# A change to a kernel

A Trainium2 kernel in raw Bass. Each change is traced through the code before it is run; then its result is given, and at the end why.

## The inputs

From the reference program:

~~~python
D_MODEL = 1024
BATCH = 1
SEQ = 512
DEPTH = 1
N_META = 16
BLOCK_Q = 128
RMS_EPS = 1e-6
FOX_HEADS = 8
FOX_HEAD_DIM = 64
FOX_WIDTH = FOX_HEADS * FOX_HEAD_DIM
FORGET_BIAS_INIT = 3.0
MLA_HEADS = 8
MLA_Q_RANK = 384
MLA_KV_RANK = 256
MLA_NOPE_DIM = 64
MLA_ROPE_DIM = 32
MLA_QK_DIM = MLA_NOPE_DIM + MLA_ROPE_DIM
MLA_V_DIM = 64
MLA_WIDTH = MLA_HEADS * MLA_V_DIM
ROPE_THETA = 10000.0
MIX_WIDTH = FOX_WIDTH + MLA_WIDTH
IN_SPLITS = [FOX_WIDTH, FOX_WIDTH, FOX_WIDTH, FOX_HEADS, MLA_Q_RANK, MLA_KV_RANK, MLA_ROPE_DIM]
IN_OFFSETS = [sum(IN_SPLITS[:i + 1]) for i in range(len(IN_SPLITS) - 1)]
IN_COLS = sum(IN_SPLITS)
N_GROUPS = 4
EXPERTS_PER_GROUP = 8
N_EXPERTS = N_GROUPS * EXPERTS_PER_GROUP
TOP_K = 2
D_EXPERT = 256
kernel_name = "hymba_fox_mla_hier_moe"
_drawn_inputs = setup_inputs
def setup_inputs(seed: int = 0) -> dict:
    key = jax.random.key(seed)
    ks = jax.random.split(key, 24)
    f32 = jnp.float32
    def nrm(k, shape, scale):
        return jax.random.normal(k, shape, f32) * scale
    def gain(k, shape):
        return 1.0 + 0.02 * jax.random.normal(k, shape, f32)
    return {
        "x": nrm(ks[0], (BATCH, SEQ, D_MODEL), 1.0),
        "meta_tokens": nrm(ks[1], (N_META, D_MODEL), 1.0),
        "g_attn": gain(ks[2], (DEPTH, D_MODEL)),
        "w_in": nrm(ks[3], (DEPTH, D_MODEL, IN_COLS), D_MODEL ** -0.5),
        "b_f": FORGET_BIAS_INIT + 0.1 * jax.random.normal(ks[4], (DEPTH, FOX_HEADS), f32),
        "g_fox_q": gain(ks[5], (DEPTH, FOX_HEAD_DIM)),
        "g_fox_k": gain(ks[6], (DEPTH, FOX_HEAD_DIM)),
        "g_q_lat": gain(ks[7], (DEPTH, MLA_Q_RANK)),
        "w_uq": nrm(ks[8], (DEPTH, MLA_Q_RANK, MLA_HEADS * MLA_QK_DIM), MLA_Q_RANK ** -0.5),
        "g_kv_lat": gain(ks[9], (DEPTH, MLA_KV_RANK)),
        "w_ukv": nrm(ks[10], (DEPTH, MLA_KV_RANK, MLA_HEADS * (MLA_NOPE_DIM + MLA_V_DIM)), MLA_KV_RANK ** -0.5),
        "g_mla_q": gain(ks[11], (DEPTH, MLA_QK_DIM)),
        "g_mla_k": gain(ks[12], (DEPTH, MLA_QK_DIM)),
        "g_fox_out": gain(ks[13], (DEPTH, FOX_WIDTH)),
        "g_mla_out": gain(ks[14], (DEPTH, MLA_WIDTH)),
        "w_o": nrm(ks[15], (DEPTH, MIX_WIDTH, D_MODEL), MIX_WIDTH ** -0.5),
        "g_ffn": gain(ks[16], (DEPTH, D_MODEL)),
        "w_group": nrm(ks[17], (DEPTH, D_MODEL, N_GROUPS), D_MODEL ** -0.5),
        "b_group": nrm(ks[18], (DEPTH, N_GROUPS), 0.01),
        "w_expert": nrm(ks[19], (DEPTH, D_MODEL, N_EXPERTS), D_MODEL ** -0.5),
        "b_expert": nrm(ks[20], (DEPTH, N_EXPERTS), 0.01),
        "w1": nrm(ks[21], (DEPTH, N_EXPERTS, D_MODEL, D_EXPERT), D_MODEL ** -0.5),
        "w3": nrm(ks[22], (DEPTH, N_EXPERTS, D_MODEL, D_EXPERT), D_MODEL ** -0.5),
        "w2": nrm(ks[23], (DEPTH, N_EXPERTS, D_EXPERT, D_MODEL), D_EXPERT ** -0.5),
    }
def setup_inputs(seed=0):
    import zlib
    import numpy as np
    out = dict(_drawn_inputs(seed))
    spreads = {}
    factors = {'g_fox_q': 2.904,
     'g_fox_k': 3.538,
     'g_q_lat': 3.333,
     'g_kv_lat': 2.785,
     'g_mla_q': 3.109,
     'g_mla_k': 3.626,
     'g_fox_out': 2.803,
     'g_mla_out': 3.446,
     'g_ffn': 3.317,
     'b_group': 6.445,
     'b_expert': 4.269}
    for name, (base, spread) in spreads.items():
        noise = np.random.default_rng([zlib.crc32(name.encode()), seed]).standard_normal(out[name].shape)
        drawn = base * np.exp(spread * noise) if base else spread * noise
        out[name] = __import__('jax').numpy.asarray(drawn.astype(out[name].dtype))
    for name, factor in factors.items():
        out[name] = (out[name] * factor).astype(out[name].dtype)
    return out
~~~

## The kernel

This version passes the check below. Parts that the changes do not touch are left out, as marked.

~~~python
from contextlib import ExitStack
import concourse.bass as bass
from concourse import mybir
F32 = mybir.dt.float32
F32R = mybir.dt.float32r
BF16 = mybir.dt.bfloat16
I32 = mybir.dt.int32
U32 = mybir.dt.uint32
ALU = mybir.AluOpType
ACT = mybir.ActivationFunctionType
X = mybir.AxisListType.X
P = 128
# ... lines 13 to 16 left out
SEQ = 512
META = 16
L = SEQ + META
NT = SEQ // P
MT = NT
TOKEN_TILES = [MT] + list(range(NT))
DK = D // P
H = 8
HD = 64
FOX = H * HD
FOX_AUG = HD + 4
QR = 384
KVR = 256
ROPE = 32
HALF = ROPE // 2
NOPE = 64
MQK = NOPE + ROPE
MLA_AUG = MQK + 1
MLA = H * HD
QRK = QR // P
KVRK = KVR // P
QUP = H * MQK
KVUP = H * (NOPE + HD)
IN_COLS = 3 * FOX + H + QR + KVR + ROPE
NG = 4
EPG = 8
NE = NG * EPG
F = 256
FK = F // P
SLOTS = 64
RING = 6
HOLD = 4
FULL = NE // RING
REM = NE % RING
ROUTE = NG + NE
BLOCKS = {
    "ffcq": (3 * FOX, H + QR),
    "v": (2 * FOX, FOX),
    "k": (FOX, FOX),
    "q": (0, FOX),
# ... lines 57 to 62 stand in the diff
    return slice(t * P, t * P + rows(t))
def key_cols(t):
    return slice(0, META) if t == MT else slice(META + t * P, META + (t + 1) * P)
def block_cols(j):
    return slice(L - P, L) if j == MT else slice(j * P, (j + 1) * P)
def new_cols(j):
    return slice(NT * P, L) if j == MT else slice(j * P, (j + 1) * P)
def by_block(u):
    return u[0] in ("v", "ckv")
def unit_rows(u):
# ... lines 73 to 86 stand in the diff
    turns = [u for what, u in steps if what == "turn"]
    return units, steps, turns
def build(nc, a, out, slots=SLOTS):
    units, steps, turns = projection_plan()
    unit_no = {u: n for n, u in enumerate(units)}
    turn_no = {u: n for n, u in enumerate(turns)}
    by_act = lambda u: u[0] in ("k", "q")
    by_dve = lambda u: u[0] in ("ffcq", "ckv", "cum")
# ... lines 95 to 98 left out
    rooted = [("x", t) for t in TOKEN_TILES] + [u for u in units if u in headed or u in staged]
    root_no = {u: n for n, u in enumerate(rooted)}
    up_units = [("kv", t) for t in TOKEN_TILES] + [("uq", t) for t in range(NT)]
# ... lines 102 to 104 left out
    with ExitStack() as ctx:
        sem_names = {}
        def sem(name):
            sem_names[name] = ctx.enter_context(nc.semaphore(name))
            return sem_names[name]
        end = [ARENA]
        def place(name, shape, dt, offset):
            return nc.alloc_sbuf_tensor_at(name, shape, dt, offset=offset)
# ... lines 113 to 116 left out
        def new(name, shape, dt=F32):
            n = 1
            for s in shape[1:]:
                n *= s
            return place(name, shape, dt, region(n * (2 if dt == BF16 else 4)))
        SLOT = (2 * DK * F + FK * D) * 4
# ... lines 123 to 127 left out
        block_bytes = {b: DK * BLOCKS[b][1] * 4 for b in BLOCK_ORDER}
        w_at, at = {}, ring + HOLD * SLOT
        for b in reversed(BLOCK_ORDER):
            at -= block_bytes[b]
            w_at[b] = at
        at -= DK * L * 4
        u_lo_at = w_at["q"] - DK * L * 4
        for b in ("ffcq", "v", "k"):
            w_at[b] -= DK * L * 4
        narrow = H * (SEQ + L) * 2
        hi_at = {"ffcq": r_qk + D * 4, "v": r_qk + D * 4 + block_bytes["ffcq"], "k": ring,
                 "q": ring + narrow, "ckv": w_at["k"]}
        qTb = place("qTb", [MLA_AUG, H, SEQ], BF16, ring)
        kTb = place("kTb", [MLA_AUG, H, L], BF16, ring + H * SEQ * 2)
        assert at >= ring and ring + block_bytes["k"] <= w_at["v"]
        assert hi_at["q"] + block_bytes["q"] <= w_at["k"]
        w_in = {b: place(f"w_in_{b}", [P, DK, BLOCKS[b][1]], F32, w_at[b]) for b in BLOCK_ORDER}
        w_lo = {b: place(f"w_lo_{b}", [P, DK, BLOCKS[b][1]], F32R, w_at[b]) for b in BLOCK_ORDER}
        w_hi = {b: place(f"w_hi_{b}", [P, DK, BLOCKS[b][1]], F32R, hi_at[b]) for b in BLOCK_ORDER}
        uT_lo = place("uT_lo", [P, DK, L], F32R, u_lo_at)
        w_uq = place("w_uq", [P, QRK, QUP], F32, ring + 3 * SLOT)
        w_ukv = place("w_ukv", [P, KVRK, KVUP], F32, ring + 3 * SLOT + QRK * QUP * 4)
        past_up = ring + 3 * SLOT + QRK * QUP * 4 + KVRK * KVUP * 4
        rope_cs = place("rope_cs", [P, NT, ROPE], F32, past_up)
        rope_k = place("rope_k", [P, NT + 1, ROPE], F32, past_up + NT * ROPE * 4)
# ... lines 153 to 155 left out
        assert past_up + 6400 <= ring + 4 * SLOT
# ... lines 157 to 159 left out
        assert region((NT * P + L) * H * 4) == r_qk
        xm = place("xm", [META, D], F32, r_qk)
# ... lines 162 to 173 left out
        assert r_qk + 2 * SLOT <= r_moe
# ... lines 175 to 178 left out
        r_l = region((QRK * SEQ + KVRK * L) * 4)
        cqT = place("cqT", [P, QRK, SEQ], F32, r_l)
        ckvT = place("ckvT", [P, KVRK, L], F32, r_l + QRK * SEQ * 4)
        hsb = [place(f"hsb{b}", [P, F], F32, r_l + 1024 * b) for b in range(2)]
        sil = [place(f"sil{b}", [P, FK, slots], F32, r_l + 2048 + 512 * b) for b in range(2)]
        hT = [place(f"hT{b}", [P, FK, slots], F32, r_l + 3072 + 512 * b) for b in range(2)]
        ysb = place("ysb", [slots, D], F32, r_l + 4096)
        w_ob = place("w_ob", [P, DK - WO_A, D], F32, r_l)
        zero_i = place("zero_i", [P, P], I32, r_l)
        iota_i = place("iota_i", [P, slots], I32, r_l + P * 4)
        r_p = region(9216)
        scale_x = [place(f"scale_x{b}", [P, P], F32, r_p + 6144 + 512 * b) for b in range(2)]
        sq = [place(f"sq{b}", [P, QUP], F32, r_p + 3072 * b) for b in range(2)]
        rope_g = place("rope_g", [P, H, ROPE], F32, r_p + 6144)
        rope_t = place("rope_t", [P, 4, H, HALF], F32, r_p + 7168)
        ST = H * MLA_AUG * 4
        r_s = region(2 * ST)
        probT = [place(f"probT{b}", [P, 3, 512], F32, r_p + 6144 * b) for b in range(2)]
        sums_s = [place(f"sums_s{b}", [P, SEQ], F32, ring + narrow + SEQ * 4 * b) for b in range(2)]
        assert r_p + 12288 <= r_s + 2 * ST and narrow + 2 * SEQ * 4 <= SLOT
        scrap = place("scrap", [P, D], F32, r_s)
# ... lines 200 to 205 stand in the diff
        r_tri = region(2 * P * 4)
        tri = place("tri", [P, P], F32, r_tri)
        ones = place("ones", [P, P], F32, r_tri + P * 4)
        tok_hot = place("tok_hot", [P, NT, 2, NE], F32, r_tri)
        causal = new("causal", [P, P], BF16)
        last_rows = new("last_rows", [P, 1])
        identb = new("identb", [P, P], BF16)
        before = new("before", [P, P], BF16)
        onesb = new("onesb", [P, P], BF16)
        g_attn = new("g_attn_c", [P, DK])
        g_ffn = new("g_ffn_c", [P, DK])
        g_ffn_r = new("g_ffn_r", [P, DK])
        g_mix = new("g_mix_c", [P, DK])
        g_ql = new("g_ql_c", [P, QRK])
# ... lines 220 to 222 left out
        gr_q = new("gr_q", [P, ROPE])
        gr_k = new("gr_k", [P, ROPE])
# ... lines 225 to 229 left out
        kr = new("kr", [P, NT + 1, ROPE])
        r_kr = region((NT + 1) * ROPE * 4)
        krr = place("krr", [P, NT + 1, ROPE], F32, r_kr)
# ... lines 233 to 240 left out
        junk = new("junk", [P, ROPE])
        b_route = new("b_route", [P, ROUTE])
        late_end = [r_p]
        def late_new(name, shape, dt=F32):
# ... lines 245 to 248 left out
            assert late_end[0] <= r_s
# ... lines 250 to 281 left out
        assert end[0] <= 229344
        ps = ctx.enter_context(nc.psum_tensor("ps", [P, 8, 512], F32))
# ... lines 284 to 288 left out
        consts_in, masks_made, vecs_made = sem("consts_in"), sem("masks_made"), sem("vecs_made")
        ident_made, early_in, late_in = sem("ident_made"), sem("early_in"), sem("late_in")
        eps_made, dve_gf = sem("eps_made"), sem("dve_gf")
        x_in = [sem(f"x_in{t}") for t in range(NT + 1)]
        win_in = {b: sem(f"win_in_{b}") for b in BLOCK_ORDER}
        wup_in, route_in = sem("wup_in"), sem("route_in")
        act_step, dve_step, pool_step = sem("act_step"), sem("dve_step"), sem("pool_step")
        roots_made, scale_made = sem("roots_made"), sem("scale_made")
# ... lines 297 to 302 stand in the diff
                                                    sem("logf_made"))
        up_done, up_squares, up_sums, up_roots = sem("up_done"), sem("up_squares"), sem("up_sums"), sem("up_roots")
        up_vals, up_staged, up_turned, up_out = sem("up_vals"), sem("up_staged"), sem("up_turned"), sem("up_out")
        narrowed, max_scored, maxed = sem("narrowed"), sem("max_scored"), sem("maxed")
        row_turned, row_out = sem("row_turned"), sem("row_out")
        scored, exped, pv_done, o_done = sem("scored"), sem("exped"), sem("pv_done"), sem("o_done")
# ... lines 309 to 341 left out
        w_in_v = a["w_in"][0].rearrange("(k p) n -> p k n", p=P)
# ... lines 343 to 356 left out
        KEY_BLOCKS = [(0, 0, 0), (1, 1, 0), (MT, 1, SEQ + META - P), (2, 2, 0), (3, 2, SEQ + META - 2 * P)]
        BANK_WIDTH = [SEQ, SEQ + META - P + META, 2 * (SEQ + META) - 5 * P]
        def first_query(j):
            return SEQ - META if j == MT else max(0, j * P - META)
        MAX_ORDER = [3, 2, 1, 0]
        def query_keys(i):
            return META + P * (i + 1)
        def max_scores(i):
# ... lines 365 to 367 left out
            bank, c0 = {2: (4, META), 1: (5, 0), 0: (5, query_keys(1))}[i]
# ... lines 369 to 398 left out
        def turned_x(j):
            r = rows(TOKEN_TILES[j])
            b0 = 4 + 2 * (j % 2)
            return ps[:, b0:b0 + 2, 0:DK // 2 * r].rearrange("p q (k n) -> p q k n", n=r)
        def halves_x(tile, j):
            return tile[:, :, key_cols(TOKEN_TILES[j])].rearrange("p (q k) n -> p q k n", q=2)
        def unit_emptied(eng, n):
            of_act = lambda u: u[0] == "v"
            if of_act(units[n]):
                eng.wait_ge(v_copied, sum(of_act(u) for u in units[:n + 1]))
            else:
                eng.wait_ge(unit_freed, sum(not of_act(u) for u in units[:n + 1]))
# ... lines 411 to 413 left out
        def _(sp):
            sp.dma_start(xm[:, :], a["meta_tokens"]).then_inc(x_in[MT], 16)
# ... lines 416 to 418 left out
            for b in BLOCK_ORDER:
                c0, n = BLOCKS[b]
                if b == BLOCK_ORDER[1]:
                    sp.wait_ge(early_in, EARLY * 16)
                sp.dma_start(w_in[b][:, :, :], w_in_v[:, :, c0:c0 + n]).then_inc(win_in[b], 16)
# ... lines 424 to 427 left out
            sp.wait_ge(projected, len(units))
            sp.dma_start(w_uq[:, :, :], a["w_uq"][0].rearrange("(p k) n -> p k n", k=QRK)).then_inc(wup_in, 16)
# ... lines 430 to 437 left out
            sp.dma_start(rope_k[0:META, 0, :], rope_v[SEQ:L, :]).then_inc(rope_in, 16)
            sp.dma_start(rope_k[META:P, 0, :], rope_v[0:P - META, :]).then_inc(rope_in, 16)
            sp.dma_start(rope_k[:, 1:NT, :], rope_v[P - META:NT * P - META, :].rearrange("(t p) c -> p t c", p=P)
                         ).then_inc(rope_in, 16)
            sp.dma_start(rope_k[:, MT, :], rope_v[SEQ - P:SEQ, :]).then_inc(rope_in, 16)
# ... lines 443 to 505 left out
        def _(pool):
# ... lines 507 to 510 left out
            with nc.allow_non_contiguous_dma("small vectors"):
                def early(dst, src):
                    pool.dma_start(dst, src).then_inc(early_in, 16)
                def late_const(dst, src):
                    pool.dma_start(dst, src).then_inc(late_in, 16)
                pool.dma_start(g_attn[:, :], a["g_attn"][0].rearrange("(k p) -> p k", p=P)).then_inc(consts_in, 16)
# ... lines 517 to 552 left out
            pool.affine_select(out=last_rows[:, :], in_=last_rows[:, :], compare_op=ALU.is_ge, fill=0.0,
                               base=META - P, pattern=[[0, 1]], channel_multiplier=1).then_inc(masks_made, 1)
# ... lines 555 to 607 left out
            def scale_wo(chunks):
                for c in chunks:
                    pool.wait_ge(wo_in[c // WO_A], 16)
                    pool.tensor_scalar(wo_chunk(c), wo_chunk(c), g_mix[:, c:c + 1], None, ALU.mult
# ... lines 612 to 618 left out
            pool.wait_ge(projected, unit_no[("k", NT - 1)] + 1)
# ... lines 620 to 688 left out
        def _(act):
            step = stepper(act, act_step)
            def u_high(j):
                act.wait_ge(turned, j + 1)
                act.activation(halves_x(uT_hi, j), turned_x(j), ACT.Copy).then_inc(u_hi_made, 1)
            def w_high(b):
                act.wait_ge(win_in[b], 16)
                if b == BLOCK_ORDER[0]:
                    act.wait_ge(consts_in, 16)
                if b in ("k", "q", "ckv"):
                    before_b = BLOCK_ORDER[BLOCK_ORDER.index(b) - 2]
                    act.wait_ge(projected, unit_no[(before_b, NT - 1)] + 1)
                for k in range(DK):
                    act.activation(w_hi[b][:, k, :], w_in[b][:, k, :], ACT.Copy, scale=g_attn[:, k:k + 1]
# ... lines 703 to 705 left out
            for j, t in enumerate(TOKEN_TILES):
                r = rows(t)
                src = xm[:, :] if t == MT else x[:, t, :]
# ... lines 709 to 717 left out
            w_high("ffcq")
            w_high("v")
            def empty_turn(u):
                n = turn_no[u]
                t = u[1]
                r = rows(t)
                act.wait_ge(turned, n + 1)
                src = pair(4 + 2 * (n % 2), H * r)[0:FOX_AUG, :].rearrange("p (h c) -> p h c", h=H)
                if u == ("k", MT):
                    act.wait_ge(vecs_made, 1)
# ... lines 728 to 737 stand in the diff
                    split_next = None
                act.wait_ge(projected, n + 1)
                if b == "v":
                    if t == MT:
                        act.wait_ge(masks_made, 10)
                    act.activation(value_heads(t), bank.rearrange("p (m two c) -> p m two c", two=2, c=HD), ACT.Copy,
                                   scale=last_rows[:, :] if t == MT else 1.0).then_inc(v_copied, 1)
                elif b in ("k", "q"):
# ... lines 746 to 748 left out
                    act.activation(sq[m % 2][0:r, 0:FOX], bank, ACT.Square).then_inc(squares_made, 1)
# ... lines 750 to 753 left out
                elif b == "ckv" or t != MT:
                    k = root_no[u]
                    w, c0 = (KVR, 0) if b == "ckv" else (QR, H)
                    if b == "ckv":
                        step(act.activation(junk[0:r, :], bank[:, KVR:KVR + ROPE], ACT.Square,
# ... lines 759 to 763 left out
                if u == ("ffcq", NT - 1):
# ... lines 765 to 777 left out
            def root_of_squares(group):
                act.wait_ge(sq_totals, group + 1)
                src = ps[:, 1, 448:448 + NT] if group == 0 else ps[:, ROW, 0:NT]
                act.activation(mix_root[:, group * NT:(group + 1) * NT], src, ACT.Sqrt, scale=1.0 / FOX,
# ... lines 782 to 794 left out
            def h_scale(p):
                act.wait_ge(h_inv, p + 1)
                act.activation(u2n[p % 2][:, :, :], x[:, TILE_ORDER[p], :].rearrange("p (n k) -> p k n", k=DK),
                               ACT.Copy, scale=rinv[p % 2][:, 2:3]).then_inc(u2_made, 1)
# ... lines 799 to 808 left out
            def attend(ph):
                g0 = ph * H
                at = HD if ph == 0 else MQK
                def shift_row(g):
                    act.wait_ge(row_turned, g + 1)
                    act.activation(qT[at:at + 1, g % H, :], ps[0:1, ROW, :], ACT.Copy).then_inc(row_out, 1)
# ... lines 815 to 820 left out
                def copy_output(g):
                    to, by = out_rows(g), sum_rows(g)
# ... lines 823 to 825 left out
                    act.activation(sums_s[g // 2 % 2][to, :], ps[by, OUT, :], ACT.Copy).then_inc(o_copied, 1)
                    act.activation(mixT[to, g // 2, :], ps[to, OUT, :], ACT.Copy).then_inc(o_copied, 1)
# ... lines 828 to 835 left out
            def empty_up(n):
# ... lines 837 to 839 left out
                if t == MT:
                    src = src[:, :, P - META:]
                which = 0 if kind == "uq" else 1
                dst = qT[:, :, cols(t)] if kind == "uq" else kT[:, :, new_cols(t)]
                act.activation(dst, src, ACT.Copy, scale=gc_mla[which][:, :]).then_inc(up_out, 1)
            for n, (kind, t) in enumerate(up_units):
# ... lines 846 to 850 left out
                if kind == "kv":
# ... lines 852 to 854 left out
                    act.activation(value_heads(t),
                                   kv[:, :, NOPE:].rearrange("p (m two) c -> p m two c", two=2), ACT.Copy,
                                   scale=last_rows[:, :] if t == MT else 1.0).then_inc(up_vals, 1)
# ... lines 858 to 877 left out
            def copy_hidden(it, s, first=False):
# ... lines 879 to 883 left out
                act.activation(hsb[b][:, :], ps[:, 2 + b, 0:F], ACT.Copy).then_inc(hs_out, 1)
# ... lines 885 to 891 left out
            def store_rows(it, s, first=False):
# ... lines 893 to 897 left out
                act.activation(yh[b][:, :], ps[:, 6 + b, :], ACT.Copy).then_inc(y_copied, 1)
# ... lines 899 to 918 left out
            with act.If(tripped > 0):
                for b in range(2):
                    act.wait_ge(y_stored[b], 16 * NE // 2)
                with act.Fori(0, NE) as e:
                    with act.Fori(1, SEQ // slots) as c:
# ... lines 924 to 929 left out
                        act.activation(ysb[:, :], pair(4, D)[0:slots, :], ACT.Copy).then_inc(fb_y_out, 1)
        @block.vector
        def _(dve):
            step = stepper(dve, dve_step)
            dve.memset(eps_c[:, :], EPS).then_inc(eps_made, 1)
            step(dve.memset(half_f[:, :], float(2 * 2 * SEQ)))
            dve.memset(half_f[slots:2 * slots, :], float(2 * 2 * SEQ + 1))
            dve.memset(ff[:, :, :], 0.0)
            step(dve.memset(kr[:, :, :], 0.0))
            def u_low(j):
# ... lines 940 to 946 stand in the diff
                                             in1=w_hi[b][:, k, :].bitcast(F32), op0=ALU.mult, op1=ALU.subtract
                                             ).then_inc(w_lo_made, 1)
            def norm_tokens(j):
                r = rows(TOKEN_TILES[j])
                dve.wait_ge(roots_made, j + 1)
                if j >= 2:
                    dve.wait_ge(turned, j - 1)
                step(dve.reciprocal(rinv[j % 2][0:r, 0:1], root[0][0:r, j:j + 1]))
# ... lines 955 to 966 stand in the diff
            dve.tensor_scalar(gc_mla[0][0:NOPE, :], gc_mla[0][0:NOPE, :], MQK ** -0.5, None, ALU.mult)
            dve.memset(gc_mla[0][NOPE:MLA_AUG, :], MQK ** -0.5)
            dve.memset(gc_mla[1][NOPE:MLA_AUG, :], 1.0)
            dve.memset(gc_fox[0][HD:FOX_AUG, :], 1.0)
            dve.memset(gc_fox[1][HD:FOX_AUG, :], 1.0).then_inc(vecs_made, 1)
            def empty_turn(u):
# ... lines 973 to 975 left out
                dve.wait_ge(turned, n + 1)
                bank = ps[:, 4 + 2 * (n % 2), :]
                if b == "cum":
# ... lines 979 to 981 left out
                    step(dve.tensor_scalar(cums[:, 0, :, :], cum[:, :, :], -1.0, None, ALU.mult))
                    step(dve.scalar_tensor_tensor(out=ff_e[:, :, :], in0=cum[:, :, :], scalar=-1.0,
                                                  in1=cums[:, 0, :, :], op0=ALU.mult, op1=ALU.subtract))
                    step(dve.tensor_copy(cums[:, 1, :, :], ff_e[:, :, :]))
                    step(dve.tensor_tensor(cums[:, 2, :, :], ff_e[:, :, :], cums[:, 1, :, :], ALU.subtract))
                else:
                    dst, g, kk, c = ((cqT, g_ql, QRK, cols(t)) if b == "ffcq" else
                                     (ckvT, g_kvl, KVRK, new_cols(t)))
                    src = bank[:, 0:kk * r].rearrange("p (k n) -> p k n", k=kk)
                    if b == "ckv" and t == MT:
                        src, r = src[:, :, P - META:], META
                    if turn_no[u] == min(turn_no[v] for v in turns if v[0] == "ffcq"):
                        dve.wait_ge(table_zeroed, 16)
                    dve.tensor_tensor(dst[:, :, c], src, g[:, :].unsqueeze(2).to_broadcast([P, kk, r]), ALU.mult
                                      ).then_inc(turn_dve, 1)
            for n, u in enumerate(units):
# ... lines 998 to 1000 left out
                if b == "ffcq":
                    dve.wait_ge(projected, n + 1)
                    if t != MT:
                        dve.wait_ge(roots_made, root_no[u] + 1)
                    ins = dve.tensor_tensor(ff[0:r, t, :], bank[:, 0:H], bf_b[0:r, :], ALU.add)
                    if t == MT:
# ... lines 1007 to 1009 left out
                if u in stage_no:
                    m = stage_no[u]
                    k = root_no[u]
                    if u in head_no:
                        hn = head_no[u]
                        dve.wait_ge(squares_made, hn + 1)
                        dve.tensor_reduce(ss[k % 2][0:r, :],
                                          sq[hn % 2][0:r, 0:FOX].rearrange("p (h c) -> p h c", h=H), X,
                                          ALU.add).then_inc(sums_made, 1)
# ... lines 1019 to 1021 left out
                    if m >= 2:
                        dve.wait_ge(turned, turn_no[staged[m - 2]] + 1)
                    if u in head_no:
                        st = st_fox[m % 2]
                        dve.tensor_tensor(st[0:r, :, 0:HD], bank.rearrange("p (h c) -> p h c", h=H),
                                          rinv[k % 2][0:r, :].unsqueeze(2).to_broadcast([r, H, HD]), ALU.mult
# ... lines 1028 to 1035 left out
                    else:
                        kk, c0, w = (KVRK, 0, KVR) if b == "ckv" else (QRK, H, QR)
                        if b == "ckv":
                            dve.tensor_copy(kr[0:r, t, :], bank[:, KVR:KVR + ROPE])
                        dve.tensor_scalar(st_lat[m % 2][0:r, 0:kk, :],
                                          bank[:, c0:c0 + w].rearrange("p (n k) -> p k n", k=kk),
                                          rinv[k % 2][0:r, 0:1], None, ALU.mult).then_inc(staged_done, 1)
                        dve.wait_ge(staged_done, m + 1)
                        dve.sem_inc(unit_freed, 1)
                if u == ("ffcq", NT - 1):
# ... lines 1046 to 1052 left out
                if u in (("ffcq", 0), ("ffcq", 1)):
                    w_low("v", [t])
                if t == NT - 1 and b in ("ffcq", "v", "k"):
                    w_low(BLOCK_ORDER[BLOCK_ORDER.index(b) + 2])
            empty_turn(units[-1])
            def add_fox(p):
                i = TILE_ORDER[p]
                dve.wait_ge(wo_done, 2 * p + 1)
                dve.scalar_tensor_tensor(out=x[:, i, :], in0=pair(WO_FOX, D), scalar=mix_rinv[:, i:i + 1],
                                         in1=x[:, i, :], op0=ALU.mult, op1=ALU.add).then_inc(fox_added, 1)
            def add_mla(p):
# ... lines 1064 to 1066 left out
                dve.scalar_tensor_tensor(out=x[:, i, :], in0=pair(WO_MLA, D), scalar=mix_rinv[:, NT + i:NT + i + 1],
                                         in1=x[:, i, :], op0=ALU.mult, op1=ALU.add).then_inc(h_made, 1)
# ... lines 1069 to 1076 left out
            def u2_empty(p, half):
# ... lines 1078 to 1081 left out
                dve.tensor_tensor(
                    u2T[:, k0:k0 + DK // 2, :], ps[:, TURN_U2 + half, :].rearrange("p (k n) -> p k n", k=DK // 2),
                    g_ffn_r[:, k0:k0 + DK // 2].unsqueeze(2).to_broadcast([P, DK // 2, P]), ALU.mult
                ).then_inc(u2_out, 1)
            def choose_group(p):
                dve.wait_ge(logits_done, p + 1)
                dve.wait_ge(h_inv, p + 1)
                for c0, n, to in ((0, NG, 0), (NG, NE, 8)):
# ... lines 1090 to 1095 left out
                dve.tensor_scalar(wt[:, 0:1], gtop[:, 0:1], -1.0, None, ALU.mult).then_inc(gmax_made, 1)
# ... lines 1097 to 1104 left out
            def choose_experts(p):
# ... lines 1106 to 1108 left out
                dve.tensor_scalar(gf[:, 1:2], gf[:, 0:1], float(EPG), None, ALU.mult).then_inc(dve_gf, 1)
# ... lines 1110 to 1127 left out
            def positions(p):
# ... lines 1129 to 1138 left out
                dve.scalar_tensor_tensor(out=pos_t[:, i, :], in0=ranks_all[:, i, :], scalar=float(NE),
                                         in1=esels[:, i, :], op0=ALU.mult, op1=ALU.add).then_inc(pos_made, 1)
# ... lines 1141 to 1174 left out
            for n, (kind, t) in enumerate(up_units):
# ... lines 1176 to 1184 left out
                else:
                    dve.tensor_reduce(ss[n % 2][0:r, :], sq[n % 2][0:r, :].rearrange("p (h c) -> p h c", h=H), X,
                                      ALU.add).then_inc(up_sums, 1)
# ... lines 1188 to 1235 left out
            dve.tensor_scalar(idy[:, :], ps[:, INDEX, 0:NE], half_f[:, 0:1], None, ALU.add).then_inc(idy_made, 1)
# ... lines 1237 to 1239 left out
            step(dve.tensor_reduce(most[:, :], ps[:, COUNT, 0:NE], X, ALU.max))
            dve.tensor_scalar(over[:, :], most[:, :], float(slots), None, ALU.is_gt).then_inc(over_made, 1)
            weigh(LAST)
            def dve_turned(it, s, first):
# ... lines 1244 to 1248 left out
                dve.tensor_tensor(xt[b][:, :, :], ps[:, b, 0:DK * slots].rearrange("p (k n) -> p k n", k=DK),
                                  g_ffn[:, :].unsqueeze(2).to_broadcast([P, DK, slots]), ALU.mult
                                  ).then_inc(xt_out, 1)
            def dve_gate(it, s, first):
# ... lines 1253 to 1257 left out
                dve.tensor_tensor(hT[b][:, :, :], sil[b][:, :, :], turned_hidden(b)[:, :, slots:2 * slots],
                                  ALU.mult).then_inc(hT_made, 1)
# ... lines 1260 to 1274 left out
            with dve.If(tripped > 0):
                dve.wait_ge(y_done, NE)
                with dve.Fori(0, NE) as e:
                    with dve.Fori(1, SEQ // slots) as c:
# ... lines 1279 to 1283 left out
                        dve.tensor_tensor(xt[0][:, :, :],
                                          ps[:, 0, 0:DK * slots].rearrange("p (k n) -> p k n", k=DK),
                                          g_ffn[:, :].unsqueeze(2).to_broadcast([P, DK, slots]), ALU.mult
                                          ).then_inc(fb_xt_out, 1)
                        dve.wait_ge(fb_silu, n)
                        dve.tensor_tensor(sil[0][:, :, :], sil[0][:, :, :],
                                          ps[:, 2, FK * slots:2 * FK * slots].rearrange("p (m n) -> p m n", m=FK),
                                          ALU.mult).then_inc(fb_hT, 1)
            for t in range(NT):
                dve.wait_ge(yg_in[t], 16)
                for k in range(2):
                    if k == 1:
                        dve.wait_ge(first_added, t + 1)
                    ins = dve.scalar_tensor_tensor(out=x[:, t, :], in0=yg[t][:, k, :],
                                                   scalar=coef[:, t, k:k + 1], in1=x[:, t, :], op0=ALU.mult,
                                                   op1=ALU.add)
                    ins.then_inc(out_made if k == 1 else first_added, 1)
        @block.tensor
        def _(pe):
            pe.wait_ge(ident_made, 1)
            def keep_warm(bank, count):
                for _ in range(count):
                    pe.matmul(ps[:, bank, :], identb[:, :], onesb[:, :].unsqueeze(1).to_broadcast([P, 4, P]),
                              start=True, stop=True)
            def turn(u):
# ... lines 1309 to 1313 left out
                if b == "cum":
                    pe.wait_ge(logf_made, 1)
                    pe.wait_ge(masks_made, 7)
                    for t in TOKEN_TILES:
                        dst = ps[:, b0, t * H:(t + 1) * H]
                        earlier = [] if t == MT else [MT] + list(range(t))
                        for s in earlier:
                            pe.matmul(dst, ones[0:rows(s), :], logf[0:rows(s), s, :], start=(s == MT), stop=False)
                        ins = pe.matmul(dst, tri[:, :], logf[:, t, :], start=not earlier, stop=True)
                    ins.then_inc(turned, 1)
                    return
                if b == "x":
                    j = TOKEN_TILES.index(t)
                    pe.wait_ge(scale_made, j + 1)
                    src = xm[:, :] if t == MT else x[:, t, :]
# ... lines 1329 to 1332 left out
                    ins.then_inc(turned, 1)
# ... lines 1334 to 1337 left out
                if b in ("k", "q"):
                    for h in range(H):
                        ins = pe.transpose(pair(b0, H * r)[0:FOX_AUG, h * r:(h + 1) * r], st_fox[m % 2][0:r, h, :],
                                           ident[0:r, 0:r])
                else:
                    for k in range(KVRK if b == "ckv" else QRK):
                        ins = pe.transpose(ps[:, b0, k * r:(k + 1) * r], st_lat[m % 2][0:r, k, :],
                                           ident[0:r, 0:r])
                ins.then_inc(turned, 1)
            def project(u):
                n = unit_no[u]
                b, t = u
                c0, w = BLOCKS[b]
                if u == ("ffcq", MT):
                    w = H
                if b == "ffcq":
# ... lines 1354 to 1368 stand in the diff
                turn(u) if what == "turn" else project(u)
            def sum_totals(group):
                pe.wait_ge(sq_summed, group + 1)
                if group == 1:
                    pe.wait_ge(row_out, GS)
                bank, c0 = (1, 448) if group == 0 else (ROW, 0)
# ... lines 1375 to 1398 left out
            def turn_u2(p):
                pe.wait_ge(h_made, p + 1)
                for half in range(2):
                    if p:
                        pe.wait_ge(u2_out, 2 * p - 1 + half)
                    for k in range(DK // 2):
                        kk = half * DK // 2 + k
                        ins = pe.transpose(ps[:, TURN_U2 + half, k * P:(k + 1) * P],
                                           x[:, TILE_ORDER[p], kk * P:(kk + 1) * P], ident[:, :])
# ... lines 1408 to 1419 left out
            def ranks(p):
# ... lines 1421 to 1423 left out
                dst = ps[:, RANKS, 64:64 + NE]
                for s in range(p):
                    pe.matmul(dst, onesb[:, :], picks[:, TILE_ORDER[s], :], start=(s == 0), stop=False)
                pe.matmul(dst, before[:, :], picks[:, TILE_ORDER[p], :], start=(p == 0), stop=True
                          ).then_inc(ranked, 1)
            def attend(ph):
                g0 = ph * H
                def score_maxes(g):
                    h = g % H
                    for n, i in enumerate(MAX_ORDER):
                        if g > g0 and n in (0, 2):
                            pe.wait_ge(maxed, NT * (g - 1) + n + 2)
                        keys, to = query_keys(i), max_scores(i)
                        q = qTb[0:depth(g), h, i * P:(i + 1) * P]
                        for c0 in range(0, keys, 512):
                            c1 = min(keys, c0 + 512)
                            m0 = max(c0, keys - P)
                            pe.matmul(to[:, c0:c1], q, kTb[0:depth(g), h, c0:c1], start=True, stop=False)
                            ins = pe.matmul(to[:, m0:c1], identb[:, :],
# ... lines 1443 to 1445 left out
                def turn_row(g):
# ... lines 1447 to 1449 left out
                    for i in range(NT):
                        ins = pe.transpose(ps[0:1, ROW, i * P:(i + 1) * P], nmax[g % 2][:, i:i + 1], ident[:, :])
                    ins.then_inc(row_turned, 1)
                def score(g):
                    h = g % H
                    pe.wait_ge(row_out, g + 1)
                    for n, (j, b, c0) in enumerate(KEY_BLOCKS):
                        if g > g0 and j != MT and not (j == 3):
# ... lines 1458 to 1462 left out
                        if j in (0, MT, 3):
# ... lines 1464 to 1487 left out
            for n in range(len(units) - 4, len(units)):
                unit_emptied(pe, n)
            pe.wait_ge(v_copied, len(TOKEN_TILES))
# ... lines 1491 to 1506 left out
            for n, (kind, t) in enumerate(up_units):
                r = P
                b0 = 2 * (n % 2)
                if n >= 2:
                    pe.wait_ge(up_staged, n - 1)
                    pe.wait_ge(up_vals, min(n - 1, len(TOKEN_TILES)))
# ... lines 1513 to 1525 left out
            pe.wait_ge(up_vals, len(TOKEN_TILES))
# ... lines 1527 to 1545 left out
            def index(p):
                i = TILE_ORDER[p]
                pe.wait_ge(hot_made, p + 1)
                for k in range(2):
                    ins = pe.matmul(ps[:, INDEX, 0:NE], slot_hot[:, i, k, :], tok_hot[:, i, k, :],
                                    start=(p == 0 and k == 0), stop=(p == LAST and k == 1))
                return ins
# ... lines 1553 to 1555 left out
            index(LAST).then_inc(idx_done, 1)
# ... lines 1557 to 1563 left out
            def first_products(bank, w, src):
                for j in range(2):
                    for m in range(FK):
                        dst = ps[:, bank, (j * FK + m) * slots:(j * FK + m + 1) * slots]
# ... lines 1568 to 1680 left out
~~~

## The check

Each version is built for the chip and then run in the instruction-level simulator with its race detector on. The run must end, and the outputs must be finite and agree with the reference within bounds. A version can fail by a data race, a semaphore race, a deadlock, NaN or inf, wrong values, a read of memory that it has not written, or a refusal by the build. The simulator fills memory that was never written with NaN and refuses most reads of bytes that still belong to an earlier tile. The race detector takes semaphore waits and drains, with what follows from them, as order. Queue order serves between TensorE's matmuls and transposes, except in the row-tile case below; on another engine it does not order a compute instruction's write after an earlier compute instruction's read, whatever the distance. It also counts as data races, when nothing orders them, two engines on one PSUM bank and 32-partition quadrant, reads included; two matmuls from different row tiles of one tiling mode into one bank and quadrant; and two Pool instructions in which different Q7 cores both read or both write the same 16 partitions, the cores being counted from each operand's start partition. A wait on an engine's compute instruction covers its earlier compute instructions. Most reads of SBUF or PSUM bytes last written under another tensor's name are refused, padding included.

## Change 1, to the kernel above

~~~diff
--- before.py
+++ after.py
@@ -57,6 +57,8 @@
     "ckv": (3 * FOX + H + QR, KVR + ROPE),
 }
 BLOCK_ORDER = ["ffcq", "v", "k", "q", "ckv"]
+SPREAD = ["v", "k", "ckv"]
+CG = P // 32
 def rows(t):
     return META if t == MT else P
 def cols(t):
@@ -73,14 +75,18 @@
     return P if by_block(u) else rows(u[1])
 def unit_cols(u):
     return block_cols(u[1]) if by_block(u) else key_cols(u[1])
+def in_groups(u):
+    return u[1] == MT and u[0] in SPREAD
 def projection_plan():
     units = [(b, t) for b in BLOCK_ORDER for t in TOKEN_TILES if not (b == "q" and t == MT)]
     turned = lambda u: u[0] in ("k", "q", "ckv") or (u[0] == "ffcq" and u[1] != MT)
     steps = [("turn", ("x", t)) for t in TOKEN_TILES]
     for n, u in enumerate(units):
-        steps.append(("project", u))
+        steps.append(("gather" if in_groups(u) else "project", u))
         if n >= 1 and turned(units[n - 1]):
             steps.append(("turn", units[n - 1]))
+        if 1 <= n <= len(SPREAD):
+            steps.append(("spread", (SPREAD[n - 1], MT)))
         if u == ("v", NT - 1):
             steps.append(("turn", ("cum", 0)))
     steps.append(("turn", units[-1]))
@@ -200,6 +206,11 @@
         st_fox = [place(f"st_fox{b}", [P, H, FOX_AUG], F32, r_s + ST * b) for b in range(2)]
         st_lat = [place(f"st_lat{b}", [P, QRK, P], F32, r_s + ST * b) for b in range(2)]
         st_mla = [place(f"st_mla{b}", [P, H, MLA_AUG], F32, r_s + ST * b) for b in range(2)]
+        part = {"v": place("part_v", [P, FOX], F32, r_l + QRK * SEQ * 4),
+                "k": place("part_k", [P, FOX], F32, r_l + QRK * SEQ * 4 + FOX * 4),
+                "ckv": place("part_ckv", [P, KVR + ROPE], F32, r_p + 6144)}
+        groups = place("groups", [P, P], F32, r_p + FOX * 4)
+        u_ends = [place(f"u_end{b}", [P, DK, 32], F32, r_p + 7168 + 1024 * b) for b in range(2)]
         krg = place("krg", [P, NT + 1, ROPE], F32, r_p + 6144)
         krt = place("krt", [P, 4, NT + 1, HALF], F32, r_p + 6144 + (NT + 1) * ROPE * 4)
         ident = new("ident", [P, P])
@@ -297,6 +308,8 @@
         u_hi_made, u_lo_made, w_hi_made, w_lo_made = (sem("u_hi_made"), sem("u_lo_made"), sem("w_hi_made"),
                                                       sem("w_lo_made"))
         projected, v_copied, unit_freed = sem("projected"), sem("v_copied"), sem("unit_freed")
+        groups_made, spread_done, part_copied = sem("groups_made"), sem("spread_done"), sem("part_copied")
+        ends_made = sem("ends_made")
         squares_made, sums_made, staged_done = sem("squares_made"), sem("sums_made"), sem("staged_done")
         turned, turn_act, turn_dve = sem("turned"), sem("turn_act"), sem("turn_dve")
         ff_in, ff_abs, ff_log, ff_exp, logf_made = (sem("ff_in"), sem("ff_abs"), sem("ff_log"), sem("ff_exp"),
@@ -728,10 +741,17 @@
                 which = 0 if u[0] == "q" else 1
                 dst = qT[0:FOX_AUG, :, cols(t)] if u[0] == "q" else kT[0:FOX_AUG, :, key_cols(t)]
                 act.activation(dst, src, ACT.Copy, scale=gc_fox[which][:, :]).then_inc(turn_act, 1)
+            def copy_part(m):
+                b = SPREAD[m]
+                w = BLOCKS[b][1]
+                act.wait_ge(spread_done, m + 1)
+                act.activation(part[b][:, 0:w], ps[:, (m + 3) % 4, 0:w], ACT.Copy).then_inc(part_copied, 1)
             for n, u in enumerate(units):
                 b, t = u
                 r = unit_rows(u)
                 bank = ps[0:r, n % 4, :]
+                if 2 <= n <= len(SPREAD) + 1:
+                    copy_part(n - 2)
                 if t == NT - 1 and b in ("ffcq", "v", "k"):
                     split_next = BLOCK_ORDER[BLOCK_ORDER.index(b) + 2]
                 else:
@@ -940,7 +960,16 @@
                 dve.wait_ge(u_hi_made, j + 1)
                 dve.tensor_tensor(halves_x(uT_lo, j), turned_x(j), halves_x(uT_hi, j).bitcast(F32), ALU.subtract
                                   ).then_inc(u_lo_made, 1)
+            def u_end(j):
+                side, to, at, n = {0: (0, 0, 0, META), 1: (0, META, 0, 32 - META)}.get(j, (1, 0, P - 32, 32))
+                dve.wait_ge(u_hi_made, j + 1)
+                dve.tensor_tensor(
+                    u_ends[side][:, :, to:to + n].rearrange("p (q k) n -> p q k n", q=2), turned_x(j)[:, :, :, at:at + n],
+                    g_attn[:, :].rearrange("p (q k) -> p q k", q=2).unsqueeze(3).to_broadcast([P, 2, DK // 2, n]),
+                    ALU.mult).then_inc(ends_made, 1)
             def w_low(b, halves=(0, 1)):
+                if b in SPREAD:
+                    dve.wait_ge(spread_done, SPREAD.index(b) + 1)
                 for k in range(halves[0] * DK // 2, (halves[-1] + 1) * DK // 2):
                     dve.wait_ge(w_hi_made, DK * split_order.index(b) + k + 1)
                     dve.scalar_tensor_tensor(out=w_lo[b][:, k, :], in0=w_in[b][:, k, :], scalar=g_attn[:, k:k + 1],
@@ -955,12 +984,18 @@
                 dve.tensor_scalar(scale_x[j % 2][0:r, 0:r], ident[0:r, 0:r], rinv[j % 2][0:r, 0:1], None, ALU.mult
                                   ).then_inc(scale_made, 1)
             dve.wait_ge(ident_made, 1)
+            dve.memset(groups[:, 0:P - 32], 0.0)
+            dve.tensor_reduce(groups[:, P - 32:], ident[:, :].rearrange("p (g c) -> p c g", g=CG), X, ALU.add
+                              ).then_inc(groups_made, 1)
             norm_tokens(0)
             for j in range(len(TOKEN_TILES)):
                 if j + 1 < len(TOKEN_TILES):
                     norm_tokens(j + 1)
+                if j in (0, 1, len(TOKEN_TILES) - 1):
+                    if j == 0:
+                        dve.wait_ge(consts_in, 16)
+                    u_end(j)
                 u_low(j)
-            dve.wait_ge(consts_in, 16)
             w_low("ffcq")
             dve.wait_ge(early_in, EARLY * 16)
             dve.tensor_scalar(gc_fox[0][0:HD, :], gc_fox[0][0:HD, :], HD ** -0.5, None, ALU.mult)
@@ -1354,15 +1389,45 @@
                     pe.wait_ge(u_lo_made, TOKEN_TILES.index(t) + 1)
                 if n >= 4:
                     unit_emptied(pe, n - 4)
+                if 3 <= n < 3 + len(SPREAD):
+                    pe.wait_ge(part_copied, n - 2)
                 done = DK * split_order.index(b)
                 for p, (ua, wa) in enumerate(((uT_hi, w_hi), (uT_lo, w_hi), (uT_hi, w_lo))):
                     for k in range(DK):
-                        if t == (0 if b == "q" else MT) and p != 1:
+                        if t == (MT if b == "ffcq" else 0) and p != 1:
                             pe.wait_ge(w_lo_made if p else w_hi_made, done + k + 1)
                         ins = pe.matmul(ps[0:unit_rows(u), n % 4, 0:w], ua[:, k, unit_cols(u)], wa[b][:, k, 0:w],
                                         start=(k == 0 and p == 0), stop=(k == DK - 1 and p == 2))
                 ins.then_inc(projected, 1)
+            def spread(b):
+                m = SPREAD.index(b)
+                w = BLOCKS[b][1]
+                pe.wait_ge(ends_made, 3)
+                pe.wait_ge(win_in[b], 16)
+                if m:
+                    unit_emptied(pe, m - 1)
+                for k in range(DK):
+                    g = k % CG
+                    ins = pe.matmul(ps[32 * g:32 * g + 32, (m + 3) % 4, 0:w], u_ends[0 if b == "k" else 1][:, k, :],
+                                    w_in[b][:, k, 0:w], start=k < CG, stop=k >= DK - CG)
+                ins.then_inc(spread_done, 1)
+            def gather(u):
+                n = unit_no[u]
+                b = u[0]
+                w = BLOCKS[b][1]
+                unit_emptied(pe, n - 4)
+                pe.wait_ge(groups_made, 1)
+                pe.wait_ge(part_copied, len(SPREAD) if n == 5 else SPREAD.index(b) + 1)
+                dst, side = ((ps[0:META, n % 4, 0:w], groups[:, P - 32:P - 32 + META]) if b == "k" else
+                             (ps[:, n % 4, 0:w], groups[:, :]))
+                pe.matmul(dst, side, part[b][:, 0:w], start=True, stop=True).then_inc(projected, 1)
             for what, u in steps:
+                if what == "spread":
+                    spread(u[0])
+                    continue
+                if what == "gather":
+                    gather(u)
+                    continue
                 if u == steps[-1][1] and what == "turn":
                     unit_emptied(pe, len(units) - 4)
                     keep_warm((len(units) - 4) % 4, 14)
~~~

### Trace

1. The hunks, in order.
   - Constants `SPREAD = ["v","k","ckv"]` and `CG = 4`.
   - `in_groups` and the plan: units (v,MT), (k,MT), (ckv,MT) become "gather" steps, and three "spread" steps are added.
   - New SBUF names `part_v`, `part_k`, `part_ckv`, `groups`, `u_end0` and `u_end1`, placed in r_l and r_p.
   - New semaphores `groups_made`, `spread_done`, `part_copied`, `ends_made`.
   - ScalarE: `copy_part` at n = 2, 3, 4, reading PSUM banks 3, 0, 1.
   - VectorE: `u_end`, a `spread_done` wait in `w_low`, the build of `groups`, and the `consts_in` wait moved earlier.
   - TensorE: a `part_copied` wait in `project`, the weight waits moved to tile 0, and the functions `spread` and `gather`.

2. Plan. The units are ffcq 0..4 (MT,0,1,2,3), v 5..9, k 10..14, q 15..18, ckv 19..23. The gathers are n = 5, 10, 19. TensorE runs: project 0; project 1, spread v; project 2, turn unit 1, spread k; project 3, turn unit 2, spread ckv; project 4, turn unit 3; gather 5. `turns` filters on "turn", so turn numbers are unchanged. `gather` increments `projected` once, so the counts against `unit_no` hold.

3. PSUM banks of the spreads, `(m + 3) % 4`.
   - v takes bank 3. Its first unit is n = 3, which waits `part_copied >= 1`.
   - k takes bank 0 after `unit_emptied(pe, 0)`. Unit 4 then waits `part_copied >= 2`.
   - ckv takes bank 1 after `unit_emptied(pe, 1)`. Gather 5 uses bank 1 and waits `len(SPREAD)` = 3.

   The x turns use banks 4..7. No bank is shared by two engines without a wait.

4. Do the waits form a cycle? ScalarE at n = 2 waits `spread_done` 1, issued right after project 1. At n = 3 it waits 2, which needs unit 0 freed by VectorE and unit 1 staged for its turn. At n = 4 it waits 3, which needs unit 1 freed and unit 2 staged. ScalarE's work for units 1 and 2 comes before those copies. VectorE finishes unit 1 and then enters `w_low("v", [t])`, which waits `spread_done` 1; TensorE issues that spread with no wait on unit 1's turn. `w_low("k")` at n = 4 waits 2, and ckv waits 3 much later. The spreads also wait `win_in[b]`; the printed SP loop has only the `early_in` wait. No cycle is visible.

5. Does `w_low` destroy weights that `spread` reads? `w_lo[b]` and `w_in[b]` share `w_at[b]`. The added wait on `spread_done` orders the in-place write after the read, and the name of the bytes at the read is still `w_in`. `w_hi` for k lies at ring, apart from `w_in` k. `w_hi["ckv"]` lands on k's weights only after `projected` covers (k,3). This closes.

6. `u_end` indices. For j = 0 (16 meta tokens): side 0, columns 0..15. For j = 1 (tile 0): side 0, columns 16..31, from 0..15. For j = 4 (tile 3): side 1, columns 0..31 from 96..127. Both tiles are fully written and `ends_made` reaches 3. Each operand has at most three free dims: q, k, n. The broadcast `g_attn` follows the same (q k) order as `halves_x`. Only one input is in PSUM. `u_hi_made` orders it after ScalarE's read of the bank. `u_low(j)` follows on VectorE, so the completion counted by `u_lo_made` covers `u_end`. `consts_in` precedes the first `g_attn` read and still precedes `w_low`.

7. Is the spread legal and its accumulation sound? Stationary is [128,32], moving [128,w] with w 512, 512, 288, and the output is partitions 32g..32g+31. The Trainium skill's TensorE page allows output column tiles at 0/32/64/96. All have 128 rows, hence one row tile. Within a quadrant, k = g starts and k = g + 4 stops. The PSUM page says that a starting matmul clears bits per bank and quadrant, so quadrant 1's start leaves quadrant 0's sum alone. All 128 partitions are written before `copy_part` reads them.

8. `groups`. Columns 0..95 are zero. Column 96+c is the sum over g of `ident[p, 32g+c]`, which is 1 where p % 32 = c. Gather row 96+c is thus the sum of the four partials for end column c. For v and ckv, row 96+c is position 400+96+c, which matches `block_cols(MT)` = 400..527. For k the slice 96..111 gives rows 0..15, the meta tokens, matching `key_cols(MT)`. `ident_made` is waited before, and `groups_made` on the later reduce covers the memset. All operands are fp32, with g folded into u instead of into w; the product is the same.

9. Do rows 0..95, now zero for v and ckv, hurt? V is multiplied by `last_rows`, kept only where p ≥ 112, so rows below 112 were zero already. For ckv, `src[:, :, P - META:]` keeps rows 112..127. Row sums of squares are 0 on the zero rows; whether their Sqrt bias is `eps_c` stands in omitted lines, although `eps_c` is set for such roots. `kr` rows 0..95 of MT become 0 and feed only rows that `empty_up` drops by the same slice. This holds if the root keeps its eps.

10. Bytes in r_l. cqT is 0..6143, ckvT 6144..10367, part_v 6144..8191, part_k 8192..10239. ckvT is first written by a ckv turn after n = 19; VectorE's wait on `turned` follows gathers 5 and 10 on TensorE. `zero_i` and `iota_i` are near offset 0. Closed.

11. Bytes in r_p. scale_x is 6144..7167, part_ckv 6144..7295, u_end0 7168..8191, u_end1 8192..9215, and r_s starts at 9216. part_ckv and u_end0 overlap by 128 bytes. Does the copy overwrite live data? Side 0 is read only by spread k. `copy_part(2)` waits `spread_done` 3, after spread k and after all x transposes read scale_x. VectorE's earlier writes are covered through `ends_made` and `scale_made`. The bytes gather 19 reads were last written as part_ckv, provided no omitted line writes there in between. rope_g, krg and krt share this area; krg depends by name on `kr`, made after the gather. Their writers are not printed.

12. groups is r_p + 2048..2559, inside `sq0` (0..3071). Head squares write `0:FOX`, bytes 0..2047, exactly below it. `sq1` starts at 3072. The full QUP width is used only in the up phase, after gather 19. Closed for the printed accesses.

13. Moved weight waits. v, k and ckv now wait `w_hi_made` and `w_lo_made` at tile 0, the first real projection of each; q already did, and ffcq keeps MT. The gather needs neither.

14. Weighing. No printed line gives a fault. The riskiest access is the ScalarE write of part_ckv over u_end0 and scale_x, closed by `act.wait_ge(spread_done, m + 1)` with m = 2. The residue is the output tile at partition 96 in the builder and the unprinted users of r_p. The forecast is a pass.

Verdict before the run: it passes the check (chance of passing: 82 in 100).

### Result

The version passed the check. It also gave the right result on a Trainium2 chip.

## Why change 1 passed

A near version failed with a data race:

~~~text
PsumBankConflict: PSUM bank conflict (core 0): Activation READ(ps) and the earlier DVE READ(ps) both use PSUM bank 4, partitions 0-31, and nothing orders them: the earlier instruction is DVE instruction #11 and engine Activation is only synchronized with DVE instructions through #8.
Prior Instruction I-1874 : DVE TensorTensor wait:S[turned]>=1 out=[dt.float32@u_end0_139_set:[[256, 128], [32, 8], [1, 16]]] in=[dt.float32@ps_set+2048:[[4096, 128], [512, 2], [1, 64]], dt.float32@g_attn_c_153_set:[[8, 128], [1, 8], [0, 16]]] op=AluOpType.mult  update:S[ends_made]++1
[cut]
~~~

From that version to this one (the hunks that bear on the fault; 4 others are left out):

~~~diff
--- before.py
+++ after.py
@@ -964,5 +963,5 @@
             def u_end(j):
                 side, to, at, n = {0: (0, 0, 0, META), 1: (0, META, 0, 32 - META)}.get(j, (1, 0, P - 32, 32))
-                dve.wait_ge(turned, j + 1)
+                dve.wait_ge(u_hi_made, j + 1)
                 dve.tensor_tensor(
                     u_ends[side][:, :, to:to + n].rearrange("p (q k) n -> p q k n", q=2), turned_x(j)[:, :, :, at:at + n],
~~~

The easiest place to break was the new VectorE read in `u_end`. It takes `turned_x(j)` from the same PSUM banks that ScalarE's `u_high` copies into `uT_hi`. `u_high` starts after `act.wait_ge(turned, j + 1)`. A VectorE read released by that same semaphore would be ordered after TensorE but not against ScalarE. This version uses `dve.wait_ge(u_hi_made, j + 1)`. ScalarE increments that semaphore on its copy, so its read is finished before `u_end` starts.

The near version had `dve.wait_ge(turned, j + 1)`. Its message names I-1874, a VectorE TensorTensor with `wait:S[turned]>=1`. It reads `ps_set+2048`, which is bank 4 (4 × 512 elements), and writes `u_end0`. This is `u_end(0)`. The Activation READ is not identified, but it is likely the copy in `u_high(0)`. The rule is in the stated check and in the message: two engines on one bank and quadrant need an order, reads included. The Trainium skill's PSUM page says the same of the chip, where colliding reads mostly return wrong data.

The later side holds too. `u_low(j)` follows `u_end(j)` on VectorE, so a wait on its `u_lo_made` increment covers both reads.

The trace in hindsight. Step 6 decided it: "`u_hi_made` orders it after ScalarE's read of the bank". That is the order the near version lacked. 

Step 14 ranked the `part_ckv` write as riskiest, although the neighbouring run failed at `u_end`. The simulator pass settles there the doubts of steps 9, 11 and 14: the root keeps finite values on the zero rows, unprinted users of r_p do not disturb `part_ckv`, and the output tile at partition 96 builds. The chip run separately gave the right result. Steps 9 and 11 leaned on left-out lines and said so, except that `krg` depends on `kr` was a guess.

To carry over. When a change adds a second engine's read of a PSUM tile, check that it is ordered with the other reader, for instance by a wait on that reader's completion semaphore, and not only after the producer, since two reads of one bank and quadrant also conflict.
